# A change to a kernel

A Trainium2 kernel in raw Bass. Each change is traced through the code before it is run; then its result is given, and at the end why.

## The inputs

From the reference program:

~~~python
D_MODEL = 1024
BATCH = 1
SEQ = 256
DEPTH = 2
N_EVEN = (DEPTH + 1) // 2
N_ODD = DEPTH // 2
NORM_EPS = 1e-6
D_FF = 2816
CONV_WIDTH = D_MODEL // 2
CONV_GROUPS = 8
CONV_TAPS = 3
RWKV_WIDTH = D_MODEL - CONV_WIDTH
RWKV_HEAD = 64
RWKV_HEADS = RWKV_WIDTH // RWKV_HEAD
DECAY_RANK = 32
ICLR_RANK = 32
GATE_RANK = 96
RWKV_GN_EPS = 64e-5
RWKV_SHIFT_COLS = 3 * RWKV_WIDTH + DECAY_RANK + ICLR_RANK + GATE_RANK
EVEN_IN = 3 * CONV_WIDTH + RWKV_SHIFT_COLS
_RWKV_SPLITS = (RWKV_WIDTH, 2 * RWKV_WIDTH, 3 * RWKV_WIDTH,
                3 * RWKV_WIDTH + DECAY_RANK, 3 * RWKV_WIDTH + DECAY_RANK + ICLR_RANK)
MLA_HEADS = 8
Q_RANK = 384
KV_RANK = 256
NOPE_DIM = 128
ROPE_DIM = 64
V_DIM = 128
QK_DIM = NOPE_DIM + ROPE_DIM
ODD_IN = Q_RANK + KV_RANK + ROPE_DIM
ROPE_THETA = 10000.0
Q_BLOCK = 128
ATTN_SCALE = QK_DIM ** -0.5
DEPTH_2 = 1
CHUNK = 64
D_CONV = 512
CONV_WIDTH_2 = 31
N_HEADS = 8
HEAD_DIM = 64
D_ATTN = N_HEADS * HEAD_DIM
D_MIX = D_CONV + D_ATTN
EPS = 1e-6
def setup_inputs(seed=0):
    out = dict(first_inputs(seed))
    for name, value in second_inputs(seed + 1).items():
        if name != "x":
            out[name + "_2"] = value
    return out
def setup_inputs(seed=0):
    import zlib
    import numpy as np
    out = dict(_drawn_inputs(seed))
    spreads = {}
    factors = {'rwkv_w_up': 3.009,
     'rwkv_k_k': 4.663,
     'rwkv_k_a': 7.826,
     'rwkv_ln_w': 8.0,
     'rwkv_ln_b': 5.745,
     'mla_q_a_norm': 8.0,
     'mla_kv_a_norm': 8.0,
     'mla_q_norm': 8.0,
     'mla_k_norm': 8.0,
     'ffn1_norm_2': 3.399,
     'conv_b_2': 3.432,
     'conv_ln_b_2': 7.648,
     'out_norm_conv_2': 12.328,
     'ffn2_norm_2': 4.72,
     'mix_norm_2': 3.93,
     'conv_ln_g_2': 4.027,
     'out_norm_attn_2': 8.0}
    for name, (base, spread) in spreads.items():
        noise = np.random.default_rng([zlib.crc32(name.encode()), seed]).standard_normal(out[name].shape)
        drawn = base * np.exp(spread * noise) if base else spread * noise
        out[name] = __import__('jax').numpy.asarray(drawn.astype(out[name].dtype))
    for name, factor in factors.items():
        out[name] = (out[name] * factor).astype(out[name].dtype)
    return out
~~~

## The kernel

This version passes the check below. Parts that the changes do not touch are left out, as marked.

~~~python
from contextlib import ExitStack
import numpy as np
import concourse.bass as bass
from concourse import mybir
F32 = mybir.dt.float32
F32R = mybir.dt.float32r
I32 = mybir.dt.int32
ALU = mybir.AluOpType
ACT = mybir.ActivationFunctionType
X = mybir.AxisListType.X
P = 128
T = 256
D = 1024
KD = D // P
F_FF = 2816
NORM_EPS = 1e-6
GU, DN = 2048, 1024
# ... lines 18 to 38 left out
class Steps:
    def __init__(self, sem, names):
        self.sem, self.value, self.finished = sem, {n: i + 1 for i, n in enumerate(names)}, 0
        assert len(self.value) == len(names)
    def done(self, instruction, name):
        self.finished += 1
        assert self.value[name] == self.finished, (name, self.value[name], self.finished)
        instruction.then_inc(self.sem, 1)
# ... lines 47 to 49 left out
for _name, _n in (("ident", P), ("ones", P), ("head_ones", P), ("inv_freq", ROPE // 2),
# ... lines 51 to 53 left out
    CONST_COLS[_name] = slice(_at, _at + _n)
# ... lines 55 to 86 left out
for _name, _n in (("norms", NORMS * KD), ("conv_w", CONV_TAPS * 4), ("mu", 14), ("a0", 4),
# ... lines 88 to 90 left out
    PARAM_COLS[_name] = slice(_at, _at + _n)
# ... lines 92 to 184 left out
    f = list(rows(col(5 * RW, HEADS)))
    o = list(rows(a["w_out_2"][0]))
    o = o[4:] + o[:4]
    add(ag[0][0:4], ag[0][4:6])
    add(ag[0][6:8] + k[0:2], k[2:4])
    add(k[4:8], f)
    add(q[0:4], q[4:6])
    add(q[6:8] + ag[1][0:2], ag[1][2:4])
    add(ag[1][4:8], v[0:2])
    add(v[2:6], v[6:8])
    add(o[0:2], o[2:3])
    add(o[3:5], o[5:6])
    add(o[6:7], o[7:8])
    ffn2(a["ffn2_w13_2"], a["ffn2_w2_2"])
    units = np.stack(units)
    return np.ascontiguousarray(units[:, :, :GU]), np.ascontiguousarray(units[:, :, GU:])
def build(nc, units_gu, units_dn, x_in, positions, constants, params, low_rank, final_gain, out, stages=STAGES):
    first_pair, n_units = [], 0
    for kind in stages:
        first_pair.append(n_units // 2)
        n_units += UNITS[kind]
    last_unit = [2 * b + UNITS[k] for b, k in zip(first_pair, stages)]
    with ExitStack() as ctx:
        def sb(name, shape, dt=F32):
            return ctx.enter_context(nc.sbuf_tensor(name, shape, dt))
        def sem(name):
            return ctx.enter_context(nc.semaphore(name))
        raw_gu = sb("raw_gu", [P, 2, GU])
        raw_dn = sb("raw_dn", [P, 2, DN])
        gu_hi, gu_lo = sb("gu_hi", [P, 2, GU], F32R), sb("gu_lo", [P, 2, GU], F32R)
        dn_hi, dn_lo = sb("dn_hi", [P, 2, DN], F32R), sb("dn_lo", [P, 2, DN], F32R)
        x = sb("x", [P, 2, D])
        h_both = sb("h_both", [P, KD, 2, T], F32R)
        h_hi, h_lo = h_both[:, :, 0, :], h_both[:, :, 1, :]
        silu = sb("silu", [P, 2, T])
        act32 = sb("act32", [P, 2, T])
        act_hi, act_lo = sb("act_hi", [P, 2, T], F32R), sb("act_lo", [P, 2, T], F32R)
        sumsq, rstd, rstd_half = sb("sumsq", [P, 2]), sb("rstd", [P, 2]), sb("rstd_half", [P, 2])
        eps_col = sb("eps_col", [P, 3])
        cst = sb("cst", [P, CONSTS])
        par = sb("par", [P, PARAMS])
        lora = sb("lora", [P, 2, RW])
        SLOT = 1032
        arena = sb("arena", [P, 21, SLOT])
        small = sb("small", [P, 64])
        mla_stats = sb("mla_stats", [P, 104])
        xn = arena[:, 19:21, 0:D]
        gain_row = arena[:, 18, 0:D]
        rstd_diag = arena[:, 17, 0:T].rearrange("p (t n) -> p t n", t=2)
        rstd_row = arena[:, 17, T:2 * T]
        banks = ctx.enter_context(nc.psum_tensor("banks", [P, 8, 512], F32))
        def const(name, n=P):
            return cst[0:n, CONST_COLS[name]]
        def pcol(name, i=0, n=P, at=0):
            c = PARAM_COLS[name].start + i
            return par[at:at + n, c:c + 1]
        def c4(s):
            return arena[:, s, 0:4 * T].rearrange("p (j t) -> p j t", j=4)
        def flat(s, n=4 * T, m=P):
            return arena[0:m, s, 0:n]
        ident = const("ident")
        x_loaded = [sem("x_loaded_0"), sem("x_loaded_1")]
        ident_loaded, params_loaded = sem("ident_loaded"), sem("params_loaded")
        consts_loaded, gain_loaded = sem("consts_loaded"), sem("gain_loaded")
        quarters_summed = sem("quarters_summed")
        gu_landed = [sem("gu_landed_0"), sem("gu_landed_1")]
        dn_landed = [sem("dn_landed_0"), sem("dn_landed_1")]
        gu_hi_ready, gu_lo_ready = sem("gu_hi_ready"), sem("gu_lo_ready")
        dn_hi_ready, dn_lo_ready = sem("dn_hi_ready"), sem("dn_lo_ready")
        gu_used, dn_used = sem("gu_used"), sem("dn_used")
        gate_ready, gate_summed, lo_copied, halves_added = (sem(n) for n in ("gate_ready", "gate_summed", "lo_copied",
                                                                             "halves_added"))
        silu_ready, act_ready = sem("silu_ready"), sem("act_ready")
        act_hi_ready, act_lo_ready = sem("act_hi_ready"), sem("act_lo_ready")
        squares_ready, rstd_ready = sem("squares_ready"), sem("rstd_ready")
        xT_ready, h_hi_ready, h_lo_ready = sem("xT_ready"), sem("h_hi_ready"), sem("h_lo_ready")
        diag_ready, half_ready, row_summed, row_ready = (sem(n) for n in ("diag_ready", "half_ready", "row_summed",
                                                                          "row_ready"))
        eps_ready = sem("eps_ready")
        x_ready, stored = sem("x_ready"), sem("stored")
        first_gate_landed, first_gate = [sem("first_gate_landed_0"), sem("first_gate_landed_1")], sem("first_gate")
        ones_loaded, second_gate = sem("ones_loaded"), sem("second_gate")
        final_squares, final_bias, final_root = sem("final_squares"), sem("final_bias"), sem("final_root")
        gained_ready, final_ready = sem("gained_ready"), sem("final_ready")
        last_stored = sem("last_stored")
        GATE_HALF, UP_HALF = slice(0, D), slice(D, 2 * D)
        GATE_PARTS = slice(0, D // 2), slice(D // 2, D)
        def quarter(t, c):
            return x[:, t, c * 512:(c + 1) * 512]
        lo_half = arena[:, 16, 0:4 * T].rearrange("p (u i t) -> p u i t", u=2, i=2)
        def landed(eng, sems, pair, p):
            eng.wait_ge(sems[p], 16 * (pair + 1))
        def count(eng, s, value):
            if not isinstance(value, int) or value > 0:
                eng.wait_ge(s, value)
        def hi_gu(act, pair, p):
            landed(act, gu_landed, pair, p)
            count(act, gu_used, 2 * pair + p - 1)
            nc.scalar.copy(gu_hi[:, p, :], raw_gu[:, p, :]).then_inc(gu_hi_ready, 1)
        def load_dn(eng, pair, p):
            count(eng, dn_lo_ready, 2 * pair + p - 1)
            eng.dma_start(raw_dn[:, p, :], units_dn[bass.ds(2 * pair + p, 1), :, :].rearrange("a p n -> p (a n)")
                          ).then_inc(dn_landed[p], 16)
        def hi_dn(act, pair, p, n=DN):
            landed(act, dn_landed, pair, p)
            count(act, dn_used, 2 * pair + p - 1)
            nc.scalar.copy(dn_hi[:, p, 0:n], raw_dn[:, p, 0:n]).then_inc(dn_hi_ready, 1)
        def lo_gu(dve, pair, p):
            dve.wait_ge(gu_hi_ready, 2 * pair + p + 1)
            nc.vector.tensor_tensor(gu_lo[:, p, :], raw_gu[:, p, :], gu_hi[:, p, :].bitcast(F32),
                                    ALU.subtract).then_inc(gu_lo_ready, 1)
        def lo_dn(dve, pair, p, n=DN):
            dve.wait_ge(dn_hi_ready, 2 * pair + p + 1)
            count(dve, dn_lo_ready, 2 * pair + p)
            nc.vector.tensor_tensor(dn_lo[:, p, 0:n], raw_dn[:, p, 0:n], dn_hi[:, p, 0:n].bitcast(F32),
                                    ALU.subtract).then_inc(dn_lo_ready, 1)
        def lo_dn_pool(pool, pair, p, n=DN):
            pool.wait_ge(dn_hi_ready, 2 * pair + p + 1)
            count(pool, dn_lo_ready, 2 * pair + p)
            nc.gpsimd.tensor_tensor(dn_lo[:, p, 0:n], raw_dn[:, p, 0:n], dn_hi[:, p, 0:n].bitcast(F32),
                                    ALU.subtract).then_inc(dn_lo_ready, 1)
        def three_products(out, left, right, first, last, begun=None):
            pairs = ((left[0], right[0]), (left[0], right[1]), (left[1], right[0]))
            for i, (a, b) in enumerate(pairs):
                ins = nc.tensor.matmul(out, a, b, start=first and i == 0, stop=last and i == 2)
                if begun is not None and i == 0:
                    ins.then_inc(begun, 1)
            return ins
        SEAM = (("hi", 0), ("hi", 1), ("hi", 2), ("lo", 0), ("hi", 3), ("lo", 1), ("lo", 2), ("lo", 3))
        def part_of_h(pe, s, part, b):
            pe.wait_ge(h_hi_ready if part == "hi" else h_lo_ready, 4 * s + b + 1)
            return 2 * b, 2 * b + 1
        def high_products(out, w, h, first):
            nc.tensor.matmul(out, w[0], h, start=first, stop=False)
            return nc.tensor.matmul(out, w[1], h, start=False, stop=False)
        def rstds_before(s):
            return 2 * sum(k != "mla" for k in stages[:s])
        def first_bank(s):
            return 4 if s and stages[s - 1] == "mla" else 0
        def h_hi_act(act, s):
            for b in range(4):
                act.wait_ge(xT_ready, 4 * s + b + 1)
                for i in range(2):
                    k = 2 * b + i
                    ins = nc.scalar.activation(h_hi[:, k, :], banks[:, first_bank(s) + b, i * T:(i + 1) * T], ACT.Copy,
# ... lines 330 to 343 left out
                                 ).then_inc(rstd_ready, 1)
            act.wait_ge(rstd_ready, rstds_before(s) + 1)
            nc.scalar.activation(rstd[:, :], rstd[:, :], ACT.Exp, scale=-0.5).then_inc(rstd_ready, 1)
        def h_lo_dve(dve, s):
            for b in range(4):
                dve.wait_ge(h_hi_ready, 4 * s + b + 1)
                for i in range(2):
                    k = 2 * b + i
                    ins = nc.vector.scalar_tensor_tensor(
                        out=h_lo[:, k, :], in0=banks[:, first_bank(s) + b, i * T:(i + 1) * T],
                        scalar=pcol("norms", s * KD + k),
                        in1=h_hi[:, k, :].bitcast(F32), op0=ALU.mult, op1=ALU.subtract)
                ins.then_inc(h_lo_ready, 1)
        def gained_pe(pe, s):
            order = [(t, b) for t in range(2) for b in range(4)] if s == 0 else [(t, b) for b in range(4) for t in range(2)]
            for t, b in order:
                if s == 0:
                    pe.wait_ge(x_loaded[t], 16)
                elif b % 2 == 0:
                    pe.wait_ge(x_ready, 4 * s - 4 + 2 * t + b // 2 + 1)
                for i in range(2):
                    ins = nc.tensor.transpose(banks[:, first_bank(s) + b, i * T + t * P:i * T + (t + 1) * P],
                                              x[:, t, (2 * b + i) * P:(2 * b + i + 1) * P], ident)
                if t == 1:
                    ins.then_inc(xT_ready, 1)
        def rstd_row_dve(dve, s):
            dve.wait_ge(rstd_ready, rstds_before(s) + 2)
            nc.vector.tensor_scalar(rstd_half[:, :], rstd[:, :], 0.5, None, ALU.mult).then_inc(half_ready, 1)
            for t in range(2):
                ins = nc.vector.tensor_scalar(rstd_diag[:, t, :], ident, rstd[:, t:t + 1], None, ALU.mult)
            ins.then_inc(diag_ready, 1)
        def rstd_row_pe(pe, s):
            if s == 0:
                pe.wait_ge(ones_loaded, 16)
            pe.wait_ge(diag_ready, ffn_index(s) + 1)
            for t in range(2):
                ins = nc.tensor.matmul(banks[:, 7, t * P:(t + 1) * P], const("ones"), rstd_diag[:, t, :], start=True, stop=True)
            ins.then_inc(row_summed, 1)
        def rstd_row_act(act, s):
            act.wait_ge(row_summed, ffn_index(s) + 1)
            nc.scalar.copy(rstd_row, banks[:, 7, 0:T]).then_inc(row_ready, 1)
        def ffn_index(s):
            return sum(k == "ffn" for k in stages[:s])
        def add_to_x(dve, s):
            if s + 1 < len(stages) and stages[s] != "ffn":
                lo_gu(dve, first_pair[s + 1], 0)
            if stages[s] == "ffn":
                dve.wait_ge(half_ready, ffn_index(s) + 1)
            elif stages[s] == "fox":
                wait(dve, FX, "act", "rs_conv")
                wait(dve, FX, "dve", ("attn", 3))
            scale = rstd_half if stages[s] == "ffn" else FST["rs_conv"] if stages[s] == "fox" else None
            for t in range(2):
                for c in range(2):
                    if 2 * t + c < 3:
                        dve.wait_ge(quarters_summed, 3 * s + 2 * t + c + 1)
                    else:
                        dve.wait_ge(gu_used if stages[s] == "even" else dn_used, last_unit[s])
                    nc.vector.scalar_tensor_tensor(
                        out=x[:, t, c * 512:(c + 1) * 512], in0=banks[:, (0 if stages[s] == "mla" else 4) + 2 * t + c, :],
                        scalar=1.0 if scale is None else scale[:, t:t + 1],
                        in1=x[:, t, c * 512:(c + 1) * 512], op0=ALU.mult, op1=ALU.add).then_inc(x_ready, 1)
        FIRST_BOTH, LAST_BOTH = 2, FFN_UNITS - 2
        def both_before(f):
            return f // FFN_UNITS * (LAST_BOTH - FIRST_BOTH + 1) - FIRST_BOTH
        def ffn_act(act, pair, p, f, ahead, both=None, load=True):
            if load:
                load_dn(act, pair + p, 1 - p)
            hi_dn(act, pair, p)
            if both is not None:
                act.wait_ge(gate_summed, both + 1)
                nc.scalar.copy(lo_half[:, p, 0, :], banks[:, 2 * p, T:2 * T]).then_inc(lo_copied, 1)
            act.wait_ge(gate_ready, f + 1)
            nc.scalar.activation(silu[:, p, :], silu[:, p, :], ACT.Silu).then_inc(silu_ready, 1)
            if both is not None:
                act.wait_ge(gu_used, 2 * pair + p + 1)
                nc.scalar.copy(lo_half[:, p, 1, :], banks[:, 2 * p + 1, T:2 * T]).then_inc(lo_copied, 1)
                hi_gu(act, pair + 1, p)
            act.wait_ge(act_ready, f + 1)
            nc.scalar.copy(act_hi[:, p, :], act32[:, p, :]).then_inc(act_hi_ready, 1)
            if ahead and both is None:
                hi_gu(act, pair + 1, p)
        FIRST_UP_BANKS = (5, 3)
        SECOND_BANK = 2
        def seam_bank(s):
            return 4 - first_bank(s)
        def ffn_dve(dve, pair, p, f, ahead, both=None, bank=None, up_bank=None):
            if both is None:
                bank = 2 * p if bank is None else bank
                up_bank = bank if up_bank is None else up_bank
                dve.wait_ge(gu_used, 2 * pair + p + 1)
                nc.vector.tensor_tensor(silu[:, p, :], banks[:, bank, 0:T], rstd_row, ALU.mult).then_inc(gate_ready, 1)
                dve.wait_ge(silu_ready, f + 1)
                nc.vector.tensor_tensor(act32[:, p, :], silu[:, p, :], banks[:, up_bank, T:2 * T],
                                        ALU.mult).then_inc(act_ready, 1)
            else:
                dve.wait_ge(lo_copied, 2 * both + 1)
                nc.vector.tensor_tensor(silu[:, p, :], banks[:, 2 * p, 0:T], lo_half[:, p, 0, :],
                                        ALU.add).then_inc(halves_added, 1)
                dve.wait_ge(halves_added, 2 * both + 1)
                nc.vector.tensor_tensor(silu[:, p, :], silu[:, p, :], rstd_row, ALU.mult).then_inc(gate_ready, 1)
                dve.wait_ge(lo_copied, 2 * both + 2)
                nc.vector.tensor_tensor(act32[:, p, :], banks[:, 2 * p + 1, 0:T], lo_half[:, p, 1, :],
                                        ALU.add).then_inc(halves_added, 1)
                dve.wait_ge(silu_ready, f + 1)
                dve.wait_ge(halves_added, 2 * both + 2)
                nc.vector.tensor_tensor(act32[:, p, :], silu[:, p, :], act32[:, p, :], ALU.mult).then_inc(act_ready, 1)
                lo_gu(dve, pair + 1, p)
            dve.wait_ge(act_hi_ready, f + 1)
            nc.vector.tensor_tensor(act_lo[:, p, :], act32[:, p, :], act_hi[:, p, :].bitcast(F32),
                                    ALU.subtract).then_inc(act_lo_ready, 1)
            if ahead and both is None:
                lo_gu(dve, pair + 1, p)
        def ffn_first_up(pe, s):
            pair, bank = first_pair[s], seam_bank(s)
            if s > 0:
                pe.wait_ge(gu_lo_ready, 2 * pair + 1)
            gate, up = banks[:, bank, 0:T], banks[:, FIRST_UP_BANKS[0] if s == 0 else bank, T:2 * T]
            def gate_part(part, b):
                if s == 0 and part == "hi" and b % 2 == 0:
                    pe.wait_ge(first_gate, b + 2)
                for k in part_of_h(pe, s, part, b):
                    w = slice(k * P, (k + 1) * P)
                    if part == "hi":
                        high_products(gate, (gu_hi[:, 0, w], gu_lo[:, 0, w]), h_hi[:, k, :], k == 0)
                    else:
                        nc.tensor.matmul(gate, gu_hi[:, 0, w], h_lo[:, k, :], start=False, stop=k == KD - 1)
            if s == 0:
                for part, b in (("hi", 0), ("hi", 1), ("hi", 2), ("hi", 3), ("lo", 0), ("lo", 1)):
                    gate_part(part, b)
                pe.wait_ge(gu_hi_ready, 1)
                for k in range(KD):
                    w = slice((KD + k) * P, (KD + k + 1) * P)
                    nc.tensor.matmul(up, gu_hi[:, 0, w], h_hi[:, k, :], start=k == 0, stop=False)
                for b in (2, 3):
                    gate_part("lo", b)
                for k in range(KD):
                    w = slice((KD + k) * P, (KD + k + 1) * P)
                    nc.tensor.matmul(up, gu_hi[:, 0, w], h_lo[:, k, :], start=False, stop=False)
                pe.wait_ge(gu_lo_ready, 1)
                for k in range(KD):
                    w = slice((KD + k) * P, (KD + k + 1) * P)
                    ins = nc.tensor.matmul(up, gu_lo[:, 0, w], h_hi[:, k, :], start=False, stop=k == KD - 1)
                ins.then_inc(gu_used, 1)
                return
            for part, b in SEAM:
                gate_part(part, b)
            for k in range(KD):
                w = slice((KD + k) * P, (KD + k + 1) * P)
                ins = three_products(up, (gu_hi[:, 0, w], gu_lo[:, 0, w]), (h_hi[:, k, :], h_lo[:, k, :]),
                                     k == 0, k == KD - 1)
            ins.then_inc(gu_used, 1)
        def high_first(s):
            return s == 0 or stages[s - 1] == "even"
        def second_up_high_first(pe, s):
            pair = first_pair[s]
            for side in range(2):
                if s == 0:
                    pe.wait_ge((second_gate, gu_hi_ready)[side], side + 1)
                else:
                    pe.wait_ge(gu_hi_ready, 2 * pair + 2)
                for k in range(KD):
                    w = slice((side * KD + k) * P, (side * KD + k + 1) * P)
                    sums = banks[:, (SECOND_BANK, FIRST_UP_BANKS[1])[side], side * T:(side + 1) * T]
                    nc.tensor.matmul(sums, gu_hi[:, 1, w], h_hi[:, k, :], start=k == 0, stop=False)
                    nc.tensor.matmul(sums, gu_hi[:, 1, w], h_lo[:, k, :], start=False, stop=False)
            pe.wait_ge(gu_lo_ready, 2 * pair + 2)
            for side in range(2):
                for k in range(KD):
                    w = slice((side * KD + k) * P, (side * KD + k + 1) * P)
                    sums = banks[:, (SECOND_BANK, FIRST_UP_BANKS[1])[side], side * T:(side + 1) * T]
# ... lines 515 to 537 stand in the diff
            for t in range(2):
                tok = slice(t * P, (t + 1) * P)
                for c in range(2):
                    w = slice(c * 512, (c + 1) * 512)
                    ins = three_products(banks[:, 4 + 2 * t + c, :], (act_hi[:, p, tok], act_lo[:, p, tok]),
                                         (dn_hi[:, p, w], dn_lo[:, p, w]), first, last)
                    if last and 2 * t + c < 3:
                        ins.then_inc(quarters_summed, 1)
            ins.then_inc(dn_used, 1)
        def ffn_number(s):
            return FFN_UNITS * sum(k == "ffn" for k in stages[:s])
        HALF = FFN_UNITS // 2
        FINAL_SS, FINAL_BIAS, FINAL_R = small[:, 52:56], small[:, 56:58], small[:, 58:60]
        x_gained = raw_gu[:, 0, 0:512]
        FINAL_X = 4 * len(stages)
        def final_root_act(act, t):
            act.wait_ge(final_bias, t + 1)
            act.wait_ge(final_squares, 2 * t + 2)
            nc.scalar.activation(FINAL_R[:, t:t + 1], FINAL_SS[:, 2 * t + 1:2 * t + 2], ACT.Ln, scale=1.0 / D,
                                 bias=FINAL_BIAS[:, t:t + 1]).then_inc(final_root, 1)
            act.wait_ge(final_root, 2 * t + 1)
            nc.scalar.activation(FINAL_R[:, t:t + 1], FINAL_R[:, t:t + 1], ACT.Exp, scale=-0.5).then_inc(final_root, 1)
        def final_act(act):
            nc.scalar.preload_act_table_set("natural_log_exp_and_others")
            def square(i):
                act.wait_ge(x_ready, FINAL_X - 3 + i)
                nc.scalar.activation(xn[:, i // 2, i % 2 * 512:(i % 2 + 1) * 512], quarter(i // 2, i % 2), ACT.Square,
                                     accum_out=FINAL_SS[:, i:i + 1]).then_inc(final_squares, 1)
            for i in range(3):
                square(i)
            final_root_act(act, 0)
            square(3)
            final_root_act(act, 1)
            act.wait_ge(gained_ready, 1)
            act.wait_ge(final_root, 4)
            nc.scalar.activation(quarter(1, 0), x_gained, ACT.Copy, scale=FINAL_R[:, 1:2]).then_inc(final_ready, 1)
            act.wait_ge(final_ready, 1)
            act.dma_start(out[:, 1, 0:512], quarter(1, 0)).then_inc(last_stored, 16)
            act.wait_ge(last_stored, 16)
        def final_pool(pool):
            for t in range(2):
                pool.wait_ge(final_squares, 2 * t + 1)
                nc.gpsimd.tensor_scalar(FINAL_BIAS[:, t:t + 1], FINAL_SS[:, 2 * t:2 * t + 1], 1.0 / D, NORM_EPS,
                                        ALU.mult, ALU.add).then_inc(final_bias, 1)
        def final_dve(dve):
            dve.wait_ge(gain_loaded, 16)
            dve.wait_ge(x_ready, FINAL_X)
            dve.wait_ge(gu_hi_ready, n_units - 1)
            dve.wait_ge(gu_lo_ready, n_units - 1)
            nc.vector.tensor_tensor(x_gained, quarter(1, 0), gain_row[:, 0:512], ALU.mult).then_inc(gained_ready, 1)
            def scaled(t, c):
                nc.vector.scalar_tensor_tensor(out=quarter(t, c), in0=quarter(t, c), scalar=FINAL_R[:, t:t + 1],
                                               in1=gain_row[:, c * 512:(c + 1) * 512], op0=ALU.mult, op1=ALU.mult
                                               ).then_inc(x_ready, 1)
            dve.wait_ge(final_root, 2)
            scaled(0, 0)
            scaled(0, 1)
            dve.wait_ge(final_root, 4)
            scaled(1, 1)
        def ffn_all_act(act, s):
            b, f = first_pair[s], ffn_number(s)
            if s == 0:
                h_hi_act(act, s)
                landed(act, gu_landed, 0, 0)
                nc.scalar.copy(gu_hi[:, 0, UP_HALF], raw_gu[:, 0, UP_HALF]).then_inc(gu_hi_ready, 1)
                for t in range(2):
                    squares_act(act, s, t, loaded=True)
                inverse_root_act(act, s)
                landed(act, gu_landed, 0, 1)
                nc.scalar.copy(gu_hi[:, 1, GATE_HALF], raw_gu[:, 1, GATE_HALF]).then_inc(second_gate, 1)
                act.wait_ge(second_gate, 1)
                nc.scalar.copy(gu_hi[:, 1, UP_HALF], raw_gu[:, 1, UP_HALF]).then_inc(gu_hi_ready, 1)
# ... lines 610 to 630 left out
        def ffn_all_dve(dve, s):
            b, f = first_pair[s], ffn_number(s)
            if s == 0:
                for i, part in enumerate(GATE_PARTS):
                    dve.wait_ge(first_gate_landed[i], 16)
                    nc.vector.tensor_copy(gu_hi[:, 0, part], raw_gu[:, 0, part]).then_inc(first_gate, 1)
                    dve.wait_ge(first_gate, 2 * i + 1)
                    nc.vector.tensor_tensor(gu_lo[:, 0, part], raw_gu[:, 0, part], gu_hi[:, 0, part].bitcast(F32),
# ... lines 639 to 643 left out
            else:
                if s == 0:
                    dve.wait_ge(gu_hi_ready, 1)
                    nc.vector.tensor_tensor(gu_lo[:, 0, UP_HALF], raw_gu[:, 0, UP_HALF], gu_hi[:, 0, UP_HALF].bitcast(F32),
                                            ALU.subtract).then_inc(gu_lo_ready, 1)
# ... lines 649 to 678 left out
        def ffn_all_pe(pe, s):
# ... lines 680 to 685 left out
            else:
                ffn_up(pe, b, 1, f + 1, both=False)
# ... lines 688 to 694 left out
            ffn_up(pe, b + 1 + i, 0, f + 2 + 2 * i, both=s + 1 < len(stages))
            ffn_down(pe, b + i, 1, f + 1 + 2 * i, False, False)
            ffn_up(pe, b + 1 + i, 1, f + 3 + 2 * i, both=False)
# ... lines 698 to 709 left out
        def gu_weights(pe, s, u):
            pair, p = unit(s, u)
            pe.wait_ge(gu_lo_ready, 2 * pair + p + 1)
            return lambda a, n: (gu_hi[:, p, a:a + n], gu_lo[:, p, a:a + n])
# ... lines 714 to 717 left out
        def channel_tile(out, w, base, m=P):
            for k in range(KD):
                ins = three_products(out, w(base + k * m, m), (h_hi[:, k, :], h_lo[:, k, :]), k == 0, k == KD - 1)
            return ins
        def part_used(eng, s, u, part):
            eng.wait_ge((gu_used, dn_used)[part], 2 * first_pair[s] + u + 1)
# ... lines 724 to 789 left out
        def rows64(g):
            return slice(64 * g, 64 * g + 64)
        def problem(g, j, m):
            return 8 * g + 2 * j + m
        def chunk_of(n):
            return slice(n * CHUNK, (n + 1) * CHUNK)
        QUADS = [(j, m, g, c) for j in range(4) for m in range(2) for g in range(2) for c in range(2)]
        EV = {}
        if "even" in stages:
            for eng, names in zip(("pe", "act", "dve", "pool"), even_names()):
                EV[eng] = Steps(sem(f"rwkv_{eng}_steps"), names)
        def after(eng, who, name):
            if who == "pe" and name[0] == "tile" and name[1] % 3:
                part_used(eng, stages.index("even"), name[1] // 3, name[1] % 3 - 1)
            else:
                eng.wait_ge(EV[who].sem, EV[who].value[name])
# ... lines 806 to 830 left out
        def even_act(act, s):
# ... lines 832 to 847 left out
            def copy_a(g, first):
                return cp(ga.rearrange("p (g b q) c -> p g b q c", g=2, b=2)[:, g, :, :, CHUNK:P],
                          two(first)[:, :, 0:256].rearrange("p b (q c) -> p b q c", c=CHUNK))
# ... lines 851 to 991 left out
            def conv_hi(a, b):
                for j in range(a, b):
                    after(act, "dve", ("y_conv", j))
                    done(cp(h_hi[:, j, :], c4(YC)[:, j, :]), ("conv_hi", j))
# ... lines 996 to 1007 left out
            for j in range(4):
                after(act, "dve", ("gated", j))
                done(cp(h_hi[:, 4 + j, :], c4(YS)[:, j, :]), ("y_hi", j))
# ... lines 1011 to 1015 left out
        def even_dve(dve, s):
# ... lines 1017 to 1204 left out
            for some in ((0, 1, 2), (3,)):
# ... lines 1206 to 1209 left out
                for j in some:
                    after(dve, "act", ("conv_hi", j))
                    done(tt(h_lo[:, j, :], c4(YC)[:, j, :], h_hi[:, j, :].bitcast(F32), ALU.subtract), ("conv_lo", j))
# ... lines 1213 to 1216 left out
            def y_lo(j):
                after(dve, "act", ("y_hi", j))
                done(tt(h_lo[:, 4 + j, :], y[:, j, :], h_hi[:, 4 + j, :].bitcast(F32), ALU.subtract), ("y_lo", j))
# ... lines 1220 to 1235 left out
        def even_pe(pe, s):
# ... lines 1237 to 1247 left out
            def tile(i, ks=range(KD)):
# ... lines 1249 to 1253 left out
                for k in ks:
                    ins = three_products(tile_place(i), w((DN if place == 1 else 0) + k * m, m), (h_hi[:, k, :], h_lo[:, k, :]),
                                         k == 0, k == KD - 1)
                if ks[-1] == KD - 1:
                    if place == 0:
                        done(ins, ("tile", i))
                    else:
                        ins.then_inc((gu_used, dn_used)[place - 1], 1)
                return ins
            def low_rank(name, first, a, b, i):
                for j in range(4):
                    ins = mm(banks[:, first + j // 2, (j % 2) * T:(j % 2 + 1) * T], lora[a:b, i, j * P:(j + 1) * P],
                             low(a, b, i), start=True, stop=True)
                done(ins, name)
            def over_heads(name, slot, first):
                for b in range(2):
                    ins = mm(banks[:, first + b, :], const("head_ones"), arena[:, slot, b * 512:(b + 1) * 512],
# ... lines 1271 to 1321 left out
            for part, b in SEAM:
                for k in part_of_h(pe, s, part, b):
                    hi, lo = w(k * P, P)
                    if part == "hi":
                        high_products(tile_place(0), (hi, lo), h_hi[:, k, :], k == 0)
                    else:
                        ins = mm(tile_place(0), hi, h_lo[:, k, :], start=False, stop=k == KD - 1)
# ... lines 1329 to 1419 left out
            U, W = slice(0, CHUNK), slice(CHUNK, P)
# ... lines 1421 to 1479 left out
            def row(k):
# ... lines 1481 to 1484 left out
                for t in range(2):
                    for c in range(2):
                        ins = three_products(banks[:, 4 + 2 * t + c, :],
                                             (h_hi[:, k, t * P:(t + 1) * P], h_lo[:, k, t * P:(t + 1) * P]),
# ... lines 1489 to 1492 left out
                if place:
                    ins.then_inc((gu_used, dn_used)[place - 1], 1)
                elif k == KD - 1:
                    ins.then_inc(gu_used, 1)
# ... lines 1497 to 1503 left out
        BLOCKS_Q = (slice(0, P), slice(P, 3 * P))
        def wait(eng, S, who, name):
            eng.wait_ge(S[who].sem, S[who].value[name])
        def stage_steps(kind, names):
            if kind not in stages:
                return {}
            return {eng: Steps(sem(f"{kind}_{eng}_steps"), n) for eng, n in names.items()}
# ... lines 1511 to 1572 left out
        positions_loaded = sem("positions_loaded")
# ... lines 1574 to 1579 left out
        def mla_pool_done(pool):
            def done(ins, name):
                MS["pool"].done(ins, name)
                pool.wait_ge(MS["pool"].sem, MS["pool"].finished)
# ... lines 1584 to 1676 left out
        def mla_act(act, s):
# ... lines 1678 to 1693 left out
            def hi_c(blocks, bank, at, gain):
                for i, j in enumerate(blocks):
                    ins = nc.scalar.activation(h_hi[:, j, :], banks[:, bank, (at + i) * T:(at + i + 1) * T], ACT.Copy,
# ... lines 1697 to 1726 left out
            def inverse_roots(n, g, bias):
# ... lines 1728 to 1733 left out
                both = of_heads[f"rs_{n}"][:, g, :, :]
                done(nc.scalar.activation(both, both, ACT.Exp, scale=-0.5), (f"rs_{n}", g))
# ... lines 1736 to 1767 left out
            def outputs(g, i):
                wait(act, MS, "pe", ("o", g, i))
                k = 4 * g + 2 * i
                done(cp(h_hi[:, k:k + 2, :], banks[:, k, :].rearrange("p (h t) -> p h t", h=2)), ("hi", g, i))
# ... lines 1772 to 1823 left out
        def mla_dve(dve, s):
# ... lines 1825 to 1840 left out
            def lo_c(blocks, bank, gain):
                for i, j in enumerate(blocks):
                    ins = stt(out=h_lo[:, j, :], in0=banks[:, bank, i * T:(i + 1) * T], scalar=gain[i],
                              in1=h_hi[:, j, :].bitcast(F32), op0=ALU.mult, op1=ALU.subtract)
# ... lines 1845 to 1889 left out
            def shifts(g, i):
                wait(dve, MS, "pe", ("scores", g, i))
                heads = slice(2 * i, 2 * i + 2)
# ... lines 1893 to 1901 left out
            def normalized(g, i):
                wait(dve, MS, "act", ("exp", g, i))
                heads = slice(2 * i, 2 * i + 2)
# ... lines 1905 to 1912 left out
            def outputs(g, i):
                wait(dve, MS, "act", ("hi", g, i))
                k = 4 * g + 2 * i
                done(tt(h_lo[:, k:k + 2, :], banks[:, k, :].rearrange("p (h t) -> p h t", h=2),
                        h_hi[:, k:k + 2, :].bitcast(F32), ALU.subtract), ("lo", g, i))
# ... lines 1918 to 1951 left out
        def mla_pe(pe, s):
            done = MS["pe"].done
            mm = nc.tensor.matmul
            tokens = lambda t: slice(t * P, (t + 1) * P)
            gained_pe(pe, s)
            def block(k, t):
                return h_hi[:, k, tokens(t)], h_lo[:, k, tokens(t)]
            def project(bank, k, w, base, n, first, last):
                for t in range(2):
                    ins = three_products(banks[:, bank + t, 0:n], block(k, t), w(base, n), k == first, k == last)
# ... lines 1962 to 1975 left out
            ins.then_inc(gu_used, 1)
# ... lines 1977 to 1999 left out
            ins.then_inc(gu_used, 1)
            def up(out, blocks, t, w, n, first=True, last=True):
                for i, (k, base) in enumerate(blocks):
                    ins = three_products(out, block(k, t), w(base, n), first and i == 0, last and i == len(blocks) - 1)
# ... lines 2004 to 2014 left out
            up(banks[:, 5, :], ((0, 0), (1, 512)), 1, w, 512).then_inc(gu_used, 1)
# ... lines 2016 to 2027 left out
            ins.then_inc(gu_used, 1)
# ... lines 2029 to 2050 left out
            def scores(g):
                wait(pe, MS, "act", ("kT", g, 1))
                wait(pe, MS, "dve", ("qT", g, 1))
                blocks_ = ((0, slice(0, P), BLOCKS_Q[0]), (1, slice(0, T), BLOCKS_Q[1]))
# ... lines 2055 to 2074 left out
            ins.then_inc(gu_used, 1)
# ... lines 2076 to 2105 left out
            def out_row(k, w, base, split=False):
                for t in range(2):
                    if split and t == 1:
                        wait(pe, MS, "dve", ("lo", 0, 1))
                    for c in range(2):
                        ins = three_products(banks[:, 2 * t + c, :], block(k, t), w(base + c * 512, 512), k == 0, k == KD - 1)
# ... lines 2112 to 2116 left out
            out_row(0, gu_weights(pe, s, 5), 2 * n, True).then_inc(gu_used, 1)
# ... lines 2118 to 2120 left out
            out_row(3, w, D).then_inc(gu_used, 1)
# ... lines 2122 to 2127 left out
            out_row(6, w, D).then_inc(gu_used, 1)
# ... lines 2129 to 2147 left out
        fox_mask, select_r = (act_hi[:, :, :].rearrange("p a t -> p (a t)")[:, c] for c in (slice(0, 3 * P), slice(3 * P, 3 * P + 8)))
        fox_ident, c_rows = (act_lo[:, :, :].rearrange("p a t -> p (a t)")[:, c] for c in (slice(0, P), slice(P, 4 * P)))
# ... lines 2150 to 2186 left out
        fox_consts, fox_mask_ready = sem("fox_consts"), sem("fox_mask_ready")
# ... lines 2188 to 2218 left out
        def fox_act(act, s):
# ... lines 2220 to 2270 left out
            def outputs(g):
                wait(act, FX, "pe", ("o", g))
                for jj in range(2):
                    j = 2 * g + jj
                    done(nc.scalar.activation(h_hi[:, 4 + j, :], banks[:, (6, 4)[g] + jj, 0:T], ACT.Copy,
# ... lines 2276 to 2347 left out
            for j in range(4):
                wait(act, FX, "act", ("silu", j // 2, j % 2))
                done(nc.scalar.activation(h_hi[:, j, :], z_ch[:, j, :], ACT.Copy, scale=pcol("out_conv", j)), ("hi_conv", j))
# ... lines 2351 to 2357 left out
        def fox_dve(dve, s):
# ... lines 2359 to 2371 left out
            def taps(i, first, last):
                for tap in range(first, last):
# ... lines 2374 to 2381 left out
            def shifts(g, i):
                wait(dve, FX, "pe", ("scores", g, i))
                heads = slice(2 * i, 2 * i + 2)
# ... lines 2385 to 2391 left out
            def reciprocals(g, i):
                wait(dve, FX, "act", ("exp", g, i))
                heads = slice(2 * i, 2 * i + 2)
                done(nc.vector.reciprocal(softmax_cols(g, "max")[:, heads, :], softmax_cols(g, "sum")[:, heads, :]),
                     ("recip", g, i))
            def outputs(g):
                for jj in range(2):
                    j = 2 * g + jj
                    wait(dve, FX, "act", ("hi_attn", j))
                    done(stt(out=h_lo[:, 4 + j, :], in0=banks[:, (6, 4)[g] + jj, 0:T], scalar=pcol("out_attn", j),
                             in1=h_hi[:, 4 + j, :].bitcast(F32), op0=ALU.mult, op1=ALU.subtract), ("lo_attn", j))
# ... lines 2403 to 2479 left out
            for j in range(4):
                wait(dve, FX, "act", ("hi_conv", j))
                done(stt(out=h_lo[:, j, :], in0=z_ch[:, j, :], scalar=pcol("out_conv", j), in1=h_hi[:, j, :].bitcast(F32),
# ... lines 2483 to 2492 left out
        def fox_pe(pe, s):
            done = FX["pe"].done
            mm = nc.tensor.matmul
            tokens = lambda t: slice(t * P, (t + 1) * P)
            gained_pe(pe, s)
            def block(k, t):
                return h_hi[:, k, tokens(t)], h_lo[:, k, tokens(t)]
            def project(bank, ks, w, base, n=512):
                for i, k in enumerate(ks):
                    for t in range(2):
                        ins = three_products(banks[:, bank + t, 0:n], block(k, t), w(base + i * n, n), k == 0, k == KD - 1)
# ... lines 2504 to 2535 left out
            ins.then_inc(gu_used, 1)
# ... lines 2537 to 2540 left out
            project(6, (0, 1), w, 1024).then_inc(gu_used, 1)
            turn_u(0)
            project(6, (2, 3), dn(1), 0).then_inc(dn_used, 1)
            project(6, (4, 5, 6, 7), gu(2), 0).then_inc(gu_used, 1)
# ... lines 2545 to 2551 left out
            project(4, (2, 3), w, 1024).then_inc(gu_used, 1)
# ... lines 2553 to 2561 left out
            project(6, (0, 1), w, 1024).then_inc(gu_used, 1)
# ... lines 2563 to 2565 left out
            def scores(g):
                for i in range(2):
# ... lines 2568 to 2575 left out
                    for q, keys, cols in ((0, slice(0, P), slice(0, P)), (1, slice(0, T), slice(P, 3 * P))):
# ... lines 2577 to 2597 left out
            def out_row(first_bank_, k, w, base, first, last):
                for t in range(2):
                    for c in range(2):
                        ins = three_products(banks[:, first_bank_ + 2 * t + c, :], block(k, t), w(base + c * 512, 512),
                                             first, last)
# ... lines 2603 to 2612 left out
            project(6, (4, 5, 6, 7), gu(5), 0).then_inc(gu_used, 1)
# ... lines 2614 to 2620 left out
            project(4, (4, 5), w, 1024).then_inc(gu_used, 1)
# ... lines 2622 to 2633 left out
            out_row(0, 5, w, D, False, False).then_inc(gu_used, 1)
# ... lines 2635 to 2666 left out
            out_row(4, 0, w, D, True, False).then_inc(gu_used, 1)
# ... lines 2668 to 2673 left out
            out_row(4, 2, gu(9), 0, False, False).then_inc(gu_used, 1)
# ... lines 2675 to 2679 left out
        def _(sp):
            for t in range(2):
                sp.dma_start(x[:, t, :], x_in[:, t, :]).then_inc(x_loaded[t], 16)
            def load_gu(pair, p):
                count(sp, gu_lo_ready, 2 * pair + p - 1)
# ... lines 2685 to 2695 left out
            def gate_and_up(first, end):
                with sp.Fori(first, end) as pair:
                    load_gu(pair, 0)
                    load_gu(pair, 1)
            for s, (kind, base) in enumerate(zip(stages, first_pair)):
                end = base + UNITS[kind] // 2
                if s == 0:
                    gate_and_up(1, 5)
                    rest = slice(CONST_COLS["ones"].stop, CONSTS)
# ... lines 2705 to 2801 left out
~~~

## The check

Each version is built for the chip and then run in the instruction-level simulator with its race detector on. The run must end, and the outputs must be finite and agree with the reference within bounds. A version can fail by a data race, a semaphore race, a deadlock, NaN or inf, wrong values, a read of memory that it has not written, or a refusal by the build. The simulator fills memory that was never written with NaN and refuses most reads of bytes that still belong to an earlier tile. The race detector takes semaphore waits and drains, with what follows from them, as order. Queue order serves between TensorE's matmuls and transposes, except in the row-tile case below; on another engine it does not order a compute instruction's write after an earlier compute instruction's read, whatever the distance. It also counts as data races, when nothing orders them, two engines on one PSUM bank and 32-partition quadrant, reads included; two matmuls from different row tiles of one tiling mode into one bank and quadrant; and two Pool instructions in which different Q7 cores both read or both write the same 16 partitions, the cores being counted from each operand's start partition. A wait on an engine's compute instruction covers its earlier compute instructions. Most reads of SBUF or PSUM bytes last written under another tensor's name are refused, padding included.

## Change 1, to the kernel above

~~~diff
--- before.py
+++ after.py
@@ -515,23 +515,39 @@
                     ins = nc.tensor.matmul(sums, gu_lo[:, 1, w], h_hi[:, k, :], start=False, stop=k == KD - 1)
             ins.then_inc(gu_used, 1)
         def ffn_up(pe, pair, p, f, both=True):
+            if both:
+                ffn_up_joined(pe, pair, p, f)
+                return
             pe.wait_ge(gu_lo_ready, 2 * pair + p + 1)
             count(pe, act_ready, f - 1)
             for side in range(2):
                 for k in range(KD):
                     w = slice((side * KD + k) * P, (side * KD + k + 1) * P)
-                    if both:
-                        nc.tensor.matmul(banks[:, 2 * p + side, :], gu_hi[:, p, w],
-                                         h_both[:, k, :, :].rearrange("p i t -> p (i t)"), start=k == 0, stop=False)
-                        ins = nc.tensor.matmul(banks[:, 2 * p + side, 0:T], gu_lo[:, p, w], h_hi[:, k, :], start=False,
-                                               stop=k == KD - 1)
-                    else:
-                        ins = three_products(banks[:, 2 * p, side * T:(side + 1) * T],
-                                             (gu_hi[:, p, w], gu_lo[:, p, w]), (h_hi[:, k, :], h_lo[:, k, :]),
-                                             k == 0, k == KD - 1)
-                if both and side == 0:
-                    ins.then_inc(gate_summed, 1)
+                    ins = three_products(banks[:, 2 * p, side * T:(side + 1) * T],
+                                         (gu_hi[:, p, w], gu_lo[:, p, w]), (h_hi[:, k, :], h_lo[:, k, :]),
+                                         k == 0, k == KD - 1)
             ins.then_inc(gu_used, 1)
+        def high_weights(p, side, first=True):
+            for k in range(KD):
+                w = slice((side * KD + k) * P, (side * KD + k + 1) * P)
+                ins = nc.tensor.matmul(banks[:, 2 * p + side, :], gu_hi[:, p, w],
+                                       h_both[:, k, :, :].rearrange("p i t -> p (i t)"), start=first and k == 0,
+                                       stop=not first and k == KD - 1, skip_group_check=not first)
+            return ins
+        def low_weights(p, side, first=False):
+            for k in range(KD):
+                w = slice((side * KD + k) * P, (side * KD + k + 1) * P)
+                ins = nc.tensor.matmul(banks[:, 2 * p + side, 0:T], gu_lo[:, p, w], h_hi[:, k, :], start=first and k == 0,
+                                       stop=not first and k == KD - 1, skip_group_check=first)
+            return ins
+        def ffn_up_joined(pe, pair, p, f):
+            pe.wait_ge(gu_hi_ready, 2 * pair + p + 1)
+            count(pe, act_ready, f - 1)
+            high_weights(p, 0)
+            pe.wait_ge(gu_lo_ready, 2 * pair + p + 1)
+            low_weights(p, 0).then_inc(gate_summed, 1)
+            high_weights(p, 1)
+            low_weights(p, 1).then_inc(gu_used, 1)
         def ffn_down(pe, pair, p, f, first, last):
             pe.wait_ge(dn_lo_ready, 2 * pair + p + 1)
             pe.wait_ge(act_lo_ready, f + 1)
~~~

### Trace

1. The diff, one hunk, in order.
- `ffn_up` gains an early branch: with `both` true it calls `ffn_up_joined` and returns.
- The remaining body of `ffn_up` keeps only `three_products` into `banks[:, 2 * p, ...]`; the joined matmuls and the `gate_summed` increment leave it.
- `high_weights(p, side)`: eight matmuls into `banks[:, 2 * p + side, :]` (512 columns), reading `gu_hi` and `h_both`, with a new keyword `skip_group_check`.
- `low_weights(p, side)`: eight matmuls into columns `0:T` of the same bank, reading `gu_lo` and `h_hi`.
- `ffn_up_joined`: waits on `gu_hi_ready`, `act_ready`, `gu_lo_ready`; increments `gate_summed`, `gu_used`.
No new tensor, semaphore or bank.

2. The `both=False` path. The waits `gu_lo_ready >= 2 * pair + p + 1` and `act_ready >= f - 1` stay, the sixteen `three_products` calls have the same arguments, and `gu_used` rides on the last. Side 0 never incremented `gate_summed` on this path. Identical instruction stream.

3. Flags of the helpers. `high_weights` is always called with `first=True`: `start = (k == 0)`, `stop = False`, `skip_group_check = False`. `low_weights` is always called with `first=False`: `start = False`, `stop = (k == KD - 1)`, `skip_group_check = False`. Before the change: the wide matmul had `start=k == 0, stop=False`, the narrow one `start=False, stop=k == KD - 1`. One start on the first wide matmul, one stop on the last narrow matmul, as before. The builder's signature for `matmul` is not printed; the keyword carries False at every call.

4. Accumulation, p = 0, side 0, bank 0, KD = 8, T = 256.
- k = 0 high: `w = 0:128`, output 512 fp32 columns, exactly one 2 KiB bank, `start=True`.
- k = 1 to 7 high: `w = 128:256` up to `896:1024`, all 512 columns, no start.
- k = 0 to 7 low: same `w` in `gu_lo`, columns 0:256, no start.
Does any matmul overwrite where it should add? The Trainium skill, "PSUM — Partial Sum Buffer", states that a matmul with the first flag clears the written-bits of the bank and sets those of the columns it writes, and that later matmuls add where the bit is set. After k = 0 all 512 columns are set, so the fifteen others add. Columns 0:256 end as hi·h_hi + lo·h_hi, columns 256:512 as hi·h_lo: the old terms in another order. Side 1 uses bank 1 with `w` from `1024:1152` to `1920:2048`, inside GU = 2048; its start clears bank 1 only, after side 0 has stopped. For p = 1 the banks are 2 and 3. The two groups never overlap in a bank.

5. The new early read of `gu_hi[:, p, :]`. Unit n = 2·pair + p. The writer is `nc.scalar.copy(gu_hi[:, p, :], raw_gu[:, p, :]).then_inc(gu_hi_ready, 1)`. Is `gu_hi_ready >= n + 1` the copy of this unit? In stage 0, `ffn_all_act` increments once for unit 0 (UP_HALF copy) and once for unit 1, giving 2; `hi_gu` then adds one per unit: unit 2 gives 3, unit 11 gives 12. `lo_gu` waits on the same value, `dve.wait_ge(gu_hi_ready, 2 * pair + p + 1)`, before it reads the whole `gu_hi[:, p, :]`. All printed increments come from ScalarE, so each value has one instruction. The read is ordered and the wait is unambiguous.

6. The read of `gu_lo`. `pe.wait_ge(gu_lo_ready, 2 * pair + p + 1)` stands before `low_weights(p, 0)` and covers `low_weights(p, 1)` too. Closed by that line.

7. What the old position of the `gu_lo_ready` wait also gave. It used to precede the write of bank 2p; now eight matmuls run with only `gu_hi_ready >= n + 1` and `act_ready >= f - 1`. Who last touched bank 2p? Unit f − 2, same p.
- Joined predecessor, ScalarE: `nc.scalar.copy(lo_half[:, p, 0, :], banks[:, 2 * p, T:2 * T])`, followed by `lo_copied`.
- VectorE: waits `lo_copied >= 2 * both + 1`, reads `banks[:, 2 * p, 0:T]` with `halves_added`, later waits `halves_added >= 2 * both + 2`, then the product increments `act_ready`.
`act_ready` counts one per unit: unit f − 2 brings it to f − 1. For f = 4, the wait is 3, met by unit 2; for f = 11, 10, met by unit 9. That instruction follows both readers of bank 2p through semaphore waits, and also the readers of bank 2p + 1 (`lo_copied >= 2 * both + 2`). The retained `count(pe, act_ready, f - 1)` closes it.

8. The first joined units, where predecessors use special banks. `FIRST_BOTH = 2`, so f = 2 (p = 0, banks 0, 1) and f = 3 (p = 1, banks 2, 3) within a stage.
- Unit 2, bank 0: holds the transposes or, after "mla", `seam_bank(s) = 0`. `h_lo_dve` reads were awaited by TensorE through `part_of_h` in `ffn_first_up`; `h_lo_ready` itself follows `h_hi_ready`. The seam bank's VectorE reads end in unit 0's `act_ready` increment, which `f - 1` names.
- Unit 3, bank 2: unit 1 used `SECOND_BANK = 2` and `FIRST_UP_BANKS[1] = 3`, or bank 2 alone. In the `both is None` branch the gate read precedes the `act_ready` instruction on VectorE, and a wait on an instruction covers the earlier ones. `act_ready >= f - 1` names unit 1.
Neither case leaned on `gu_lo_ready`. The callers in lines 610 to 698 are partly left out.

9. Other engines on PSUM during the early matmuls. ScalarE and VectorE may work on unit f − 1 in banks 2(1 − p) and 2(1 − p) + 1; `ffn_down` and `rstd_row_act` use banks 4 to 7. Bank 2p is disjoint from these. During side 1, ScalarE copies from bank 2p while TensorE writes 2p + 1, after `gate_summed`, which sits on the last matmul into bank 2p.

10. `h_both`. It is read earlier than before, but TensorE already waited on `h_hi_ready` and `h_lo_ready` for all four parts of the stage in `ffn_first_up`. Nothing rewrites it until the next stage.

11. Increments and reuse. `gate_summed` is incremented once and `gu_used` once per joined unit, each on an engine instruction, as before. The Trainium skill, "TensorE: Matmul & The Clock Gate", states that matmuls start and end in program order, so `gu_used` on the last low matmul covers all 32. `hi_gu` waits `gu_used >= 2 * pair + p - 1` before overwriting `gu_hi`; `lo_gu` follows it through `gu_hi_ready`.

12. Deadlock? The new wait on `gu_hi_ready >= n + 1` is implied by `gu_lo_ready >= n + 1`, since `lo_gu` waits on it. The later `gu_lo_ready` wait sits before `gate_summed`; `lo_gu` for unit n is issued in `ffn_dve` of unit n − 2 and needs nothing from unit n's matmuls. The set of waits is no stronger than the old one, so no cycle arises.

13. Weighing. Flags, operands, banks and counts match the old code; only the summation order, one wait position and the new wait on `gu_hi_ready` differ. The riskiest new access is the write of bank 2p by `high_weights(p, 0)` ahead of `gu_lo_ready`, closed by `count(pe, act_ready, f - 1)`. The remaining doubt is the keyword of step 3. The version should pass.

Verdict before the run: it passes the check (chance of passing: 88 in 100).

### Result

The version passed the check. It also gave the right result on a Trainium2 chip.

## Why change 1 passed

A near version failed with a data race:

~~~text
PsumBankConflict: PSUM bank conflict (core 0): Activation READ(banks) and the earlier PE WRITE(banks) both use PSUM bank 0, partitions 0-31, and nothing orders them: the earlier instruction is PE instruction #142 and engine Activation is only synchronized with PE instructions through #134.
Prior Instruction I-4371 :  PE Matmult out=[dt.float32@banks_set:[[4096, 128], [1, 256]]] in=[dt.float32r@h_both_set+3584:[[4096, 128], [1, 256]], dt.float32r@gu_lo_set+896:[[4096, 128], [1, 128]]] start_tensor_calc=False stop_tensor_calc=True tile_size=(128, 128) tile_position=(0, 0)  update:S[gate_summed]++1
[cut]
~~~

From that version to this one (the hunks that bear on the fault; 3 others are left out):

~~~diff
--- before.py
+++ after.py
@@ -412,10 +412,10 @@
             hi_dn(act, pair, p)
             if both is not None:
-                act.wait_ge(half_summed, 2 * both + 1)
+                act.wait_ge(gate_summed, both + 1)
                 nc.scalar.copy(lo_half[:, p, 0, :], banks[:, 2 * p, T:2 * T]).then_inc(lo_copied, 1)
             act.wait_ge(gate_ready, f + 1)
             nc.scalar.activation(silu[:, p, :], silu[:, p, :], ACT.Silu).then_inc(silu_ready, 1)
             if both is not None:
-                act.wait_ge(half_summed, 2 * both + 2)
+                act.wait_ge(gu_used, 2 * pair + p + 1)
                 nc.scalar.copy(lo_half[:, p, 1, :], banks[:, 2 * p + 1, T:2 * T]).then_inc(lo_copied, 1)
                 hi_gu(act, pair + 1, p)
@@ -546,8 +544,8 @@
             pe.wait_ge(gu_hi_ready, 2 * pair + p + 1)
             count(pe, act_ready, f - 1)
-            high_weights(p, 0).then_inc(half_summed, 1)
+            high_weights(p, 0)
             pe.wait_ge(gu_lo_ready, 2 * pair + p + 1)
             low_weights(p, 0).then_inc(gate_summed, 1)
-            high_weights(p, 1).then_inc(half_summed, 1)
+            high_weights(p, 1)
             low_weights(p, 1).then_inc(gu_used, 1)
         def ffn_down(pe, pair, p, f, first, last):
~~~

The change most easily breaks at bank `2 * p` during side 0. There `high_weights(p, 0)` finishes columns 256:512 while `low_weights(p, 0)` still has eight matmuls to write into columns 0:256.

The near version put `half_summed` on `high_weights(p, 0)` and let ScalarE copy `banks[:, 2 * p, T:2 * T]` after `act.wait_ge(half_summed, 2 * both + 1)`. The message names PE #142, `I-4371`: 256 columns, `gu_lo_set+896` (k = 7), updating `gate_summed`, which makes it the last low matmul. ScalarE was synchronized only through #134, eight instructions earlier, likely the last high matmul.

The rule stands in the message, the check and the Trainium skill, "PSUM — Partial Sum Buffer": two engines on one bank and 32-partition quadrant collide even at disjoint columns, raising an error on trn2. The near version on a chip: not run.

The passing version keeps `low_weights(p, 0).then_inc(gate_summed, 1)` with `act.wait_ge(gate_summed, both + 1)`, so the copy follows the last write into the bank. Bank `2 * p + 1` is guarded likewise by `act.wait_ge(gu_used, 2 * pair + p + 1)`.

The early write ahead of `gu_lo_ready` is ordered after the readers of unit f − 2 by `count(pe, act_ready, f - 1)`.

The trace in hindsight. Steps 7 and 9 decided it. Step 7 closed the early write with `act_ready`. Step 9 noted that ScalarE's copy follows `gate_summed` on the last matmul into bank 2p, the line the near version loosened. 

Steps 5, 8, 10 and 12 rested partly on left-out lines: the `gu_hi_ready` increments of other stages, the callers with their values of `f` and `both`, and the place where `lo_gu` is issued for the first joined units. The pass settles the doubt of step 3, since the build accepts `skip_group_check=False`.

To carry over. When matmuls that share a PSUM bank are regrouped or a wait is moved past some of them, check that each other engine's read of that bank waits on the last matmul into the bank and quadrant, not into its own columns, unless the group that wrote those columns has stopped and the later matmuls wait for that read, and that the first write still follows the previous readers.
